# A change to a kernel

A Trainium2 kernel in raw Bass. Each change is traced through the code before it is run; then its result is given, and at the end why.

## The inputs

From the reference program:

~~~python
D_MODEL = 1024
BATCH = 1
SEQ = 512
DEPTH = 2
D_MIX = D_MODEL
D_FF = 4 * D_MODEL
NORM_EPS = 1e-5
SHORT_CONV = 4
ATT_HEAD_DIM = 64
ATT_Q_HEADS = (D_MIX // 2) // ATT_HEAD_DIM
ATT_KV_HEADS = ATT_Q_HEADS // 4
ATT_WINDOW = 128
ROPE_THETA = 500000.0
ROPE_DIM = ATT_HEAD_DIM // 4
ML_HEADS = 4
ML_V_DIM = (D_MIX // 2) // ML_HEADS
ML_QK_DIM = ML_V_DIM // 2
ML_CHUNK = 128
ML_NORM_EPS = 1e-6
SSM_HEAD_DIM = 64
SSM_HEADS = (D_MIX // 2) // SSM_HEAD_DIM
SSM_GROUPS = 2
SSM_STATE = 128
SSM_CHUNK = 128
RW_HEAD_DIM = 64
RW_HEADS = (D_MIX // 2) // RW_HEAD_DIM
RW_DECAY_LORA = 64
RW_AAA_LORA = 64
RW_GATE_LORA = 128
RW_LN_EPS = 64e-5
N_EVEN = (DEPTH + 1) // 2
N_ODD = DEPTH // 2
ATT_Q_W = ATT_Q_HEADS * ATT_HEAD_DIM
ATT_KV_W = ATT_KV_HEADS * ATT_HEAD_DIM
ML_QK_W = ML_HEADS * ML_QK_DIM
ML_V_W = ML_HEADS * ML_V_DIM
EVEN_IN = ATT_Q_W + 2 * ATT_KV_W + 2 * ML_QK_W + 2 * ML_V_W + 2 * ML_HEADS
EVEN_OUT = ATT_Q_W + ML_V_W
SSM_INNER = SSM_HEADS * SSM_HEAD_DIM
~~~

The reference program's inputs, by name, type and shape:

~~~text
x: float32 [1, 512, 1024]
mix_norm: float32 [2, 1024]
mlp_norm: float32 [2, 1024]
w_up: float32 [2, 1024, 4096]
w_down: float32 [2, 4096, 1024]
e_w_in: float32 [1, 1024, 2312]
e_w_out: float32 [1, 1024, 1024]
att_sinks: float32 [1, 8]
ml_conv_w: float32 [1, 4, 512]
ml_conv_b: float32 [1, 512]
ml_i_bias: float32 [1, 4]
ml_f_bias: float32 [1, 4]
ml_norm: float32 [1, 512]
o_w_in: float32 [1, 1024, 3336]
o_w_out: float32 [1, 1024, 1024]
ssm_conv_w: float32 [1, 4, 1024]
ssm_conv_b: float32 [1, 1024]
ssm_dt_bias: float32 [1, 8]
ssm_a_log: float32 [1, 8]
ssm_d: float32 [1, 8]
ssm_norm: float32 [1, 512]
rw_mu: float32 [1, 1792]
rw_w0: float32 [1, 512]
rw_w2: float32 [1, 64, 512]
rw_a0: float32 [1, 512]
rw_a2: float32 [1, 64, 512]
rw_g2: float32 [1, 128, 512]
rw_k_k: float32 [1, 512]
rw_k_a: float32 [1, 512]
rw_r_k: float32 [1, 8, 64]
rw_ln_w: float32 [1, 512]
rw_ln_b: float32 [1, 512]
final_norm: float32 [1024]
~~~

## The kernel

This version passes the check below. Parts that the changes do not touch are left out, as marked.

~~~python
from contextlib import ExitStack
import numpy as np
import concourse.bass as bass
from concourse import mybir
F32 = mybir.dt.float32
F32R = mybir.dt.float32r
ALU = mybir.AluOpType
ACT = mybir.ActivationFunctionType
AX = mybir.AxisListType
P = 128
T = 512
NT = T // P
D = 1024
KT = D // P
FF = 4096
SW = P
# ... lines 17 to 86 left out
        out[name] = at
        at += n
    return out, at
A_AT, A_N = _starts(STACK_A)
B_AT, B_N = _starts(STACK_B)
R_AT, R_N = _starts(ROWS)
E_GATES, E_Q, E_K, E_VA, E_QK, E_V, E_O = 2304, 0, 512, 640, 768, 1280, 1792
GATE_SLOT = E_GATES + 8 - P
EVEN_SLOTS = ([(GATE_SLOT, ("f", "gates"))] + [(E_QK + P * j, ("qk", j)) for j in range(4)]
              + [(E_K, ("k",)), (E_VA, ("f", "v_att"))] + [(E_Q + P * j, ("q", j)) for j in range(4)]
              + [(E_V + P * j, ("f", "v", j)) for j in range(4)] + [(E_O + P * j, ("f", "o", j)) for j in range(4)])
O_Z, O_XBC, O_DT, O_RW = 0, 512, 1536, 1544
RW_FIRST = [12] + list(range(4, 8)) + list(range(4))
RW_LAST = [13] + list(range(8, 12))
ODD_SLOTS = ([(O_DT, ("f", "dt"))] + [(O_RW + P * j, ("rw", j)) for j in RW_FIRST]
# ... lines 102 to 107 stand in the diff
        if j == 0:
            for k in range(KT):
                yield "x", k
            yield "stacks", 0
        if j == 1:
            yield "turn", ("gates",)
        if j == 4:
            yield "soft", 0
        if j == 6:
            yield "cum", 0
            yield "rope", 4
        if j == 7:
            yield "turn", ("v_att",)
        if j == 8:
            yield "dup", 0
            yield "dup", 1
        if j == 9:
            yield "rope", 0
# ... lines 126 to 137 stand in the diff
            yield "att_turn", u - 2
        if u >= 3:
            yield "att_out", u - 3
        if u < 8:
            yield "att_exp", u
        if u < 4:
            yield "g_row", u
        if u == 5:
            yield "m_exp", 0
        if u in (5, 6, 8, 9):
            yield "m_row", (5, 6, 8, 9).index(u)
        if u == 8:
            yield "w_exp", 0
            yield "w_exp", 1
        if u in (9, 10):
            yield "w_exp", u - 7
def odd_front():
# ... lines 155 to 160 left out
    for j in range(len(ODD_SLOTS)):
        yield "slot", j
# ... lines 163 to 165 left out
        for hh in range(first, last):
# ... lines 167 to 201 left out
ARENA = STAGE_AT + 2 * P
class Plan:
# ... lines 204 to 207 left out
    def put(self, *key, bank=None, times=1):
        if bank is None:
            bank = self.next
            self.next = (self.next + 1) % NBANK
        assert key not in self.at, key
        self.at[key] = (bank, self.turns[bank])
        self.turns[bank] += times
def make_plan():
    plan = Plan()
    put = plan.put
    for k in range(KT):
        put("hn", k)
    for layer in range(2):
        if layer == 0:
            for item in even_front():
                kind = item[0]
                if kind == "slot":
                    put(*EVEN_SLOTS[item[1]][1])
                elif kind == "turn":
                    put(*item[1])
                elif kind == "x" and item[1] == KT - 1:
                    put(*item, bank=plan.at["x", 0][0])
                elif kind in ("rope", "dup", "x"):
                    put(*item)
                elif kind == "stacks":
                    put("stack_a")
                    put("stack_b")
                elif kind == "score":
                    put("score", item[1], 0)
                    put("score", item[1], 1)
                elif kind == "att_turn":
                    put("turn", item[1], 0)
                    put("turn", item[1], 1)
                elif kind == "att_out":
                    put("att", item[1])
                elif kind in ("cum", "g_row", "m_row"):
                    put(*item)
            for a in range(2):
                put("k_tok", a)
# ... lines 247 to 252 stand in the diff
                for a in range(2):
                    put("num", n, a)
                if n:
                    for par in range(2):
                        put("inter", n, par)
            for f in range(4):
                put("y_ml", f)
        else:
            for item in odd_front():
                kind = item[0]
                if kind == "slot":
                    put(*ODD_SLOTS[item[1]][1])
                elif kind == "turn":
                    put(*item[1])
                elif kind == "lora":
# ... lines 268 to 291 left out
        for j in range(KT):
            put("out", layer, j, bank=j)
        put("norm", 2 * layer + 1, bank=NBANK - 1)
        for j in range(8):
            put("mlp", layer, j, bank=j, times=8)
    put("norm", 4, bank=3)
    for t in range(NT - 1):
        put("result", t, 0, bank=t)
    for t in range(NT):
        put("result", t, 1, bank=4 + t)
    put("result", NT - 1, 0, bank=0)
    return plan
def trunk(nc, dram, out):
    PLAN = make_plan()
    with ExitStack() as ctx:
# ... lines 307 to 310 left out
        def cut(tile, at, *shape):
            n = int(np.prod(shape))
            v = tile[:, at:at + n]
            if len(shape) == 2:
                v = v.rearrange("p (a b) -> p a b", b=shape[1])
            if len(shape) == 3:
                v = v.rearrange("p (a b c) -> p a b c", b=shape[1], c=shape[2])
            return v
        ps = ctx.enter_context(nc.psum_tensor("ps", [P, NBANK, BANK], F32))
        h_t = sb("h", KT * T)
        y_t = sb("y_mix", KT * T)
# ... lines 322 to 334 left out
        late = sb("late", 2 * KT * T)
# ... lines 336 to 338 left out
        arena = sb("arena", ARENA)
        rms_t = sb("rms", T)[:, :]
        stage_t = sb("relu", 2 * (T + 4))
        relu_t = cut(stage_t, 0, 2, T)
# ... lines 343 to 346 left out
        y_mix = cut(y_t, 0, KT, T)
# ... lines 348 to 369 left out
        w_cut = sem("w_cut")
# ... lines 371 to 390 left out
        def bank(key):
            return ps[:, PLAN.at[key][0], :]
# ... lines 393 to 401 left out
        def drained(eng, *key):
            b, turn = PLAN.at[key]
            eng.wait_ge(bank_free[b], turn + 1)
# ... lines 405 to 410 left out
        for layer in range(2):
            base["in", layer] = n_slots
            n_slots += len(EVEN_SLOTS if layer == 0 else ODD_SLOTS)
# ... lines 414 to 418 left out
        for layer in range(2):
            slot_use += [PLAN.at[key] for _, key in (EVEN_SLOTS if layer == 0 else ODD_SLOTS)]
# ... lines 421 to 423 left out
                slot_use.append((b, t0 + s // 8))
        w_in = [dram["e_w_in"][0], dram["o_w_in"][0]]
        w_out = [dram["e_w_out"][0], dram["o_w_out"][0]]
        pos = [0]
        def take(*shape):
            at = pos[0]
            pos[0] += int(np.prod(shape))
            assert pos[0] <= STAGE_AT, pos[0]
            return cut(arena, at, *shape)
        even_t = take(EVEN_W)
        def even_const(name):
            at, w = EVEN_AT[name]
            return even_t[:, at:at + w]
        x_tok_in = rwkv_raw[:, 0:NT * D].rearrange("p (n d) -> p n d", n=NT)
        qk_raw = rwkv_raw[:, 4096:4096 + 5 * T].rearrange("p (a t) -> p a t", a=5)
# ... lines 439 to 444 stand in the diff
        conv_in = take(4, T + 3)
        conv_out = take(4, T)
        v_ml = take(NT, 4, 129)
        o_gate = take(NT, 512)
        gain_row = o_gate.rearrange("p n d -> p (n d)")[:, 0:D]
        hn_tok = cut(y_t, 0, NT, D)
        att_p = [cut(rwkv_raw, 0, 4, 256), cut(rwkv_raw, 1024, 4, 256),
                 relu_t.rearrange("p a t -> p (a t)").rearrange("p (j k) -> p j k", k=256)]
        att_pt = y_mix[:, 4:, :].rearrange("p (a b) t -> p a b t", a=2)
        k_w = cut(arena, conv_at, NT, 256)
        w_ml = cut(late, 0, 4, 4, P)
        k_keep = cut(rwkv_raw, 0, 2, 512)
        dg = cut(arena, conv_at + 1024, 2, 4 * P)
        mtmp = cut(rwkv_raw, 3072, 2, 4 * P)
        qkw = cut(rwkv_raw, 2048, 2, 4 * P)
        n_sb = cut(rwkv_raw, 4096, 2, 2, 129 * 2)
        c_state = cut(rwkv_raw, 4096 + 1032, NT, 2, 129)
        c_tmp = cut(rwkv_raw, 4096 + 1032 + 1032, 2, 129)
        sm_at = [0]
        def tiny(*shape):
            at = sm_at[0]
            sm_at[0] += int(np.prod(shape))
            assert sm_at[0] <= 640
            return cut(small, at, *shape)
        a_mx, a_nm, a_se, a_rs, a_es, a_l = (tiny(3, 4) for _ in range(6))
        fg, af, lf, li, gg, gmax, cmx, mx, marr, mm, dfa, dfb, wi_arg, em_arg = (tiny(NT, 4) for _ in range(14))
        cumb = tiny(2, 16)
        wgt_arg = tiny(NT, 4)
        dn = tiny(2, 4)
        x_rms = tiny(NT)
        st6 = tiny(4, 6)
        mv = tiny(16, 2)
        raw = cut(rwkv_raw, 0, 14, T + 1)
        xbc = cut(arena, 0, 8, T)
        xs_tok = cut(arena, 0, NT, 512)
        kk_sq = cut(arena, 0, 4, T)
        k_gain = cut(arena, 4 * T, 4, T)
        z_f = cut(arena, 8 * T, 4, T)
        z_tok = cut(arena, 8 * T, NT, 512)
        cum_before = cut(arena, 8 * T, 4, T)
        kk_s = cut(arena, 12 * T, 4, T)
        b_s = cut(arena, 16 * T, 4, T)
        a_s = b_s
        tail = 20 * T
        decay_s = cut(arena, tail, 4, T)
        mats_rk = decay_s
        sub_tok = cut(arena, tail + 4 * T, SUB, SUB)
        kk_norm = cut(arena, tail + 4 * T, T)
        cum_now = cut(y_t, 0, 4, T)
        cum_exp = cut(y_t, 4 * T, 4, T)
        dt_f = cut(y_t, 0, T)
        s_wm = cut(y_t, 0, 2, 4 * P)
        xds = cut(y_t, 1024, 512)
        s_state = cut(y_t, 1536, 512)
        sub_prob = cut(y_t, 2048, SUB, SUB)
        inv_cols = sub_prob
        sub_inv = cut(y_t, 3072, SUB, SUB)
        inv_rows = cut(arena, tail, SUB, SUB)
        xdt = cut(arena, tail + 1024, 512)
        b_tok = cut(arena, tail + 1536, 256)
        a_turned = cut(arena, tail + 1792, P)
        sub_tmp = cut(arena, tail + 2048, 256)
        y_tmp = cut(arena, tail + 2560, 512)
        mats = cut(late, 0, 8, 4, P)
        inv_d, inv_t, inv_p = (cut(late, (4 + j) * 1024, 8, P) for j in range(3))
        inv_q = cut(late, 7168, 8, HALF)
        rhs_sb = cut(late, 7680, 512)
        k_tok, bb_tok = (cut(arena, j * 1024, 2, 512) for j in range(2))
        g_tok = cut(arena, 4 * T, 4, T)
        y_rw = cut(arena, 8 * T, NT, 512)
        s_rw = cut(arena, tail + 1024, 2, 512)
        s_sum = cut(arena, tail + 2048, 512)
        neg_u = cut(arena, tail + 2560, 512)
        t1 = cut(y_t, 3072, 512)
# ... lines 519 to 537 left out
        names = ("att_max att_exp att_probs halo rope_done v_ones conv_ready silu_done soft_e soft_l lf_ready "
                 "g_diag m_diag m_ready wl_ready mexp k_scaled qkw_ready c_ready n_keep hm_done ln_root o_sig "
# ... lines 540 to 544 left out
        S = {n: sem(n) for n in names}
        block = ctx.enter_context(nc.Block())
        @block.sync
        def _(sp):
# ... lines 549 to 563 left out
            def load(n, src):
                if n >= RING:
                    sp.wait_ge(w_cut, PARTS * (n - RING + 1))
                sp.dma_start(raw_w[:, n % RING], src).then_inc(w_full[n % RING], 16)
            for layer in range(2):
                for j, (c0, _) in enumerate(EVEN_SLOTS if layer == 0 else ODD_SLOTS):
# ... lines 570 to 581 left out
                with sp.Fori(0, 4) as i:
                    for s in range(16):
                        sp.wait_ge(w_cut, i * (16 * PARTS) + PARTS * (b0 + s - RING + 1))
                        src = (up[:, :, bass.ds(i * (KT * SW) + s * SW, SW)] if s < 8 else
                               down[:, bass.ds(i * KT, KT), (s - 8) * SW:(s - 7) * SW])
                        sp.dma_start(raw_w[:, (b0 + s) % RING], src).then_inc(w_full[(b0 + s) % RING], 16)
            for t in range(NT):
                for half, made in enumerate(("x_out", "x_out_right")):
                    sp.wait_ge(S[made], t + 1)
                    sp.dma_start(out[0, t * P:(t + 1) * P, half * 512:(half + 1) * 512],
                                 arena[:, t * D + half * 512:t * D + (half + 1) * 512]).then_inc(out_done, 16)
            sp.wait_ge(out_done, 16 * 2 * NT)
        @block.gpsimd
        def _(pool):
            n_stack = 0
            nc.gpsimd.memset(arena[:, STAGE_AT:STAGE_AT + 2 * P], 0.0).then_inc(stack_zero, 1)
            pool.wait_ge(stack_zero, 1)
            for tile, spec, at in ((arena[:, STAGE_AT:STAGE_AT + P], STACK_A, A_AT),
                                   (arena[:, STAGE_AT + P:STAGE_AT + 2 * P], STACK_B, B_AT)):
# ... lines 601 to 608 left out
                step = KT // PARTS
                for q in range(PARTS):
                    ks = slice(q * step, (q + 1) * step)
                    nc.gpsimd.tensor_tensor(w_lo[:, n % CUT, ks], raw_w[:, n % RING, ks],
                                            w_hi[:, n % CUT, ks].bitcast(F32), ALU.subtract).then_inc(w_cut, 1)
            for layer in range(2):
                for n in range(base["in", layer], base["mlp", layer]):
                    pool.wait_ge(w_high, n + 1)
                    low_part(n)
                    if n == base["out", 0] + CUT - 1:
                        pool.wait_ge(S["o_sig"], 1)
                        for t in range(NT):
                            nc.gpsimd.tensor_tensor(o_gate[:, t, :], o_gate[:, t, :], row("ml_norm", 512), ALU.mult
                                                    ).then_inc(S["o_gained"], 1)
                        for t in range(NT - 1):
                            pool.wait_ge(S["o_gained"], t + 1)
                            pool.wait_ge(S["ml_normed"], t + 1)
                            nc.gpsimd.tensor_tensor(o_gate[:, t, :], o_gate[:, t, :],
                                                    w_ml[:, t].rearrange("p h t -> p (h t)"), ALU.mult
                                                    ).then_inc(S["y_ml_gated"], 1)
                    if n == base["out", 1] + CUT - 1:
                        drained(pool, "bonus")
                        for t in range(NT):
                            drained(pool, "g_tok", t)
                        for t in range(NT):
                            drained(pool, "rv_tok", t)
                            if t >= 2:
                                pool.wait_ge(S["y_rw_ready"], t - 1)
                            term = y_term[:, t % 2, :]
                            nc.gpsimd.tensor_tensor(h8(term), h8(v_tok[:, t, :]), over(bon[:, t, :], 2, 64), ALU.mult
                                                    ).then_inc(S["affine_step"], 1)
                            pool.wait_ge(S["affine_step"], 3 * t + 1)
                            nc.gpsimd.tensor_tensor(term, term, row("rw_ln_b", 512), ALU.add
                                                    ).then_inc(S["affine_step"], 1)
                            pool.wait_ge(S["affine_step"], 3 * t + 2)
                            nc.gpsimd.tensor_tensor(term, term, g_tok[:, t, :], ALU.mult
                                                    ).then_inc(S["affine_step"], 1)
# ... lines 646 to 654 left out
        stage_a, stage_b = arena[:, STAGE_AT:STAGE_AT + P], arena[:, STAGE_AT + P:STAGE_AT + 2 * P]
        @block.tensor
        def _(pe):
# ... lines 658 to 660 left out
            def turn(key, parts):
                o = free(pe, *key)
                for j, src in enumerate(parts):
                    ins = nc.tensor.transpose(o[:, j * P:(j + 1) * P], src, ident)
                close(ins, *key)
# ... lines 666 to 676 left out
            def feature_tile(o, slot, hi, lo, cut_by, before=None):
                def pairs(k):
# ... lines 679 to 682 left out
                    return o, (w_hi[:, slot, k, :], w_lo[:, slot, k, :]), (hi[:, k, :], lo[:, k, :])
# ... lines 684 to 686 left out
            def project_in(layer, j):
                n = base["in", layer] + j
                key = (EVEN_SLOTS if layer == 0 else ODD_SLOTS)[j][1]
                close(feature_tile(free(pe, *key), n % CUT, hn_hi, hn_lo, PARTS * n,
                                   before=operand_ready(3 * layer) if j == 0 else None), *key)
# ... lines 692 to 727 left out
            def finish():
# ... lines 729 to 735 left out
                for t in range(NT - 1):
                    o = free(pe, "result", t, 1)
                    for j, src in enumerate(result_parts(t, 1)[:3]):
                        nc.tensor.transpose(o[:, j * P:(j + 1) * P], src, ident)
                pe.wait_ge(squared, n_sums + KT)
                o = bank(("norm", 4))
                for t in range(NT):
                    ins = mm(o[:, t:t + 1], relu_t[:, (KT - 1) % 2, t * P:(t + 1) * P], ones[:, 0:1], start=False,
# ... lines 744 to 746 left out
                for t in range(NT - 1):
                    close(nc.tensor.transpose(bank(("result", t, 1))[:, 3 * P:], result_parts(t, 1)[3], ident),
# ... lines 749 to 751 left out
                for j, src in enumerate(result_parts(NT - 1, 0)):
                    ins = nc.tensor.transpose(bank(("result", NT - 1, 0))[:, j * P:(j + 1) * P], src, ident)
                close(ins, "result", NT - 1, 0)
            def even():
                dup = even_const("dup").rearrange("p (g m) -> p g m", g=2)
                turned = 0
                for item in even_front():
                    kind, u = item[0], item[1]
                    n, g = (u // 2, u % 2) if kind in ("score", "att_out") else (None, None)
                    if kind == "slot":
                        project_in(0, u)
# ... lines 763 to 810 left out
                        close(mm(o[:, 16:32], ones, lf_, start=True, stop=True), "cum", 0)
                    elif kind in ("g_row", "m_row"):
                        pe.wait_ge(S["g_diag" if kind == "g_row" else "m_diag"], u + 1)
                        close(mm(free(pe, kind, u), ones, dg[:, u % 2, :], start=True, stop=True), kind, u)
                pe.wait_ge(S["silu_done"], 4)
                for a in range(2):
                    turn(("k_tok", a), [conv_out[:, 2 + a, n * P:(n + 1) * P] for n in range(NT)])
                for j in range(4):
                    drained(pe, "v", j)
                pe.wait_ge(S["v_ones"], 1)
                for n in range(NT):
                    tok = slice(n * P, (n + 1) * P)
                    for par in range(2):
                        o = free(pe, "qk_st", n, par)
                        r = slice(64 * par, 64 * par + 64)
                        for a in range(2):
# ... lines 827 to 832 stand in the diff
                            o = free(pe, "c_loc", n, a)
                            for par in range(2):
                                ins = mm(o[:, par * 129:(par + 1) * 129], k_w[:, n, a * P:(a + 1) * P],
                                         v_ml[:, n, 2 * a + par, :], start=True, stop=True)
                            close(ins, "c_loc", n, a)
                    pe.wait_ge(S["qkw_ready"], n + 1)
                    for a in range(2):
                        o = free(pe, "num", n, a)
                        for par in range(2):
                            hh = 2 * a + par
                            ins = mm(o[:, par * 129:(par + 1) * 129], qkw[:, n % 2, hh * P:(hh + 1) * P],
                                     v_ml[:, n, hh, :], start=True, stop=True)
                        close(ins, "num", n, a)
                    if n:
                        pe.wait_ge(S["c_ready"], n)
# ... lines 848 to 856 left out
                for f in range(4):
                    turn(("y_ml", f), [o_gate[:, n, f * P:(f + 1) * P] for n in range(NT)])
            def odd():
                for item in odd_front():
# ... lines 861 to 863 left out
                    if kind == "slot":
                        project_in(1, n)
# ... lines 866 to 1095 left out
            for n in range(NT):
                pe.wait_ge(x_normed, n + 1)
                for k in range(KT):
                    ins = nc.tensor.transpose(bank(("hn", k))[:, n * P:(n + 1) * P], hn_tok[:, n, k * P:(k + 1) * P],
# ... lines 1100 to 1108 left out
        def _(act):
# ... lines 1110 to 1115 left out
            def drain(dst, *key, src=None, scale=1.0):
                o = full(act, *key)
                A(dst, o if src is None else src, ACT.Copy, scale=scale).then_inc(free_sem(*key), 1)
# ... lines 1119 to 1121 left out
            def cut_next():
                n = next_slot[0]
                if n == n_slots:
                    return
                next_slot[0] += 1
                act.wait_ge(w_full[n % RING], 16 * (n // RING + 1))
                if n >= CUT:
                    b, turn = slot_use[n - CUT]
                    act.wait_ge(bank_full[b], turn + 1)
                    act.wait_ge(w_cut, PARTS * (n - CUT + 1))
                high_part(n)
            def square(i, k):
# ... lines 1134 to 1136 left out
                A(relu_t[:, k % 2, :], h[:, k, :], ACT.Square).then_inc(squared, 1)
            def norm(i):
# ... lines 1139 to 1141 left out
                A(rms_t, o, ACT.Sqrt, scale=1.0 / D, bias=eps[:, 0:1]).then_inc(free_sem("norm", i), 1)
                if i == 2:
                    A(token_rms, q[:, 0:NT], ACT.Sqrt, scale=1.0 / D, bias=eps[:, 0:1]).then_inc(free_sem("norm_tok"), 1)
            def token_root_mean(n):
                act.wait_ge(x_in[n], 16)
                link(A(h_t[:, n * D:(n + 1) * D], x_tok_in[:, n, :], ACT.Square, accum_out=x_rms[:, n:n + 1]))
                A(x_rms[:, n:n + 1], x_rms[:, n:n + 1], ACT.Sqrt, scale=1.0 / D, bias=eps[:, 0:1]).then_inc(x_root, 1)
            def cut_mixed(turned):
                for k in range(4):
                    A(hid_hi[:, k, :], y_mix[:, k, :], ACT.Copy).then_inc(high, 1)
                for f in range(4):
                    drain(y_mix[:, 4 + f, :], turned, f)
# ... lines 1154 to 1159 left out
            def project_out(layer):
                for k in range(KT):
                    if k < KT - 1:
                        cut_next()
                    drained(act, "out", layer, k)
                    high_gained("mlp_norm", 8 * layer + k)
                    if k == KT - 1:
                        cut_next()
                    square(2 * layer + 1, k)
            def mlp(layer):
                def hidden(i, j):
                    b, t0 = PLAN.at["mlp", layer, j]
                    act.wait_ge(bank_free[b], i * 2 + (t0 + 1))
                    A(relu_t[:, j % 2, :], relu_t[:, j % 2, :], ACT.Square).then_inc(hid_square, 1)
                    act.wait_ge(hid_square, i * 8 + (32 * layer + j + 1))
                    A(hid_hi[:, j, :], relu_t[:, j % 2, :], ACT.Copy).then_inc(hid_high, 1)
# ... lines 1176 to 1193 left out
                for s in range(16):
                    if s < 15:
                        cut_next()
                    if s < 8:
                        hidden(3, s)
                    else:
# ... lines 1200 to 1203 left out
                        if s == 15:
                            cut_next()
# ... lines 1206 to 1209 left out
            cut_next()
            token_root_mean(2)
            token_root_mean(3)
            for k in range(KT):
                o = full(act, "hn", k)
                A(hn_hi[:, k, :], o, ACT.Copy).then_inc(high, 1)
                if k == 3:
                    cut_next()
            def column_block(tile, j):
                return tile[:, :, j * P:(j + 1) * P]
            turned = 0
            f_count = 0
            def drain_feature(key, buf):
                drain(f_tile[:, buf, :], *key)
            for item in even_front():
                kind, u = item
                if kind == "slot":
                    key = EVEN_SLOTS[u][1]
                    if u == 0:
                        for k in range(KT):
                            if k % 2 == 0:
                                drain(h[:, k, :], "x", k)
# ... lines 1232 to 1235 left out
                    elif key[0] == "qk":
                        drain(conv_in[:, key[1], 3:], *key)
                    else:
                        drain(qk_raw[:, key[1] if key[0] == "q" else 4, :], *key)
                    cut_next()
# ... lines 1241 to 1254 left out
                elif kind == "turn" and u[0] == "v":
                    drain(v_ml[:, :, u[1], 0:P], *u, src=bank(u).rearrange("p (n d) -> p n d", n=NT))
                elif kind == "turn" and u[0] == "o":
                    drain(column_block(o_gate, u[1]), *u, src=bank(u).rearrange("p (n d) -> p n d", n=NT))
                elif kind == "dup":
                    act.wait_ge(S["halo"], 3)
                    drain(k_dup[:, u, P:], "dup", u)
                elif kind == "att_exp":
                    b = u % 3
                    act.wait_ge(S["att_max"], u + 1)
                    for j in range(4):
                        A(att_p[b][:, j, :], att_p[b][:, j, :], ACT.Exp, bias=a_nm[:, b, j:j + 1],
                          accum_out=a_rs[:, b, j:j + 1])
                    A(a_es[:, b, :], a_se[:, b, :], ACT.Exp).then_inc(S["att_exp"], 1)
                elif kind == "att_turn":
                    for blk in range(2):
                        drain(att_pt[:, u % 2, blk, :], "turn", u, blk)
                elif kind == "att_out":
                    n, g = u // 2, u % 2
                    o = full(act, "att", u)
                    for par in range(2):
                        r = slice(64 * par, 64 * par + 64)
                        ins = A(y_mix[r, 2 * g:2 * g + 2, n * P:(n + 1) * P],
                                o[r, par * 256:par * 256 + 256].rearrange("p (a t) -> p a t", a=2), ACT.Copy)
                    ins.then_inc(free_sem("att", u), 1)
                elif kind == "soft":
                    act.wait_ge(S["soft_e"], 1)
                    link(A(af, af, ACT.Exp, scale=-1.0))
                    A(af, af, ACT.Ln, bias=1.0).then_inc(S["soft_l"], 1)
                elif kind == "m_exp":
                    act.wait_ge(S["m_ready"], 1)
                    for ap in (dfa, dfb, wi_arg, em_arg, wgt_arg):
                        ins = A(ap, ap, ACT.Exp)
                    ins.then_inc(S["mexp"], 1)
                elif kind == "w_exp":
                    act.wait_ge(S["wl_ready"], u + 1)
                    for j in range(4):
                        ins = A(w_ml[:, u, j, :], mtmp[:, u % 2, j * P:(j + 1) * P], ACT.Exp, bias=gg[:, u, j:j + 1])
# ... lines 1293 to 1305 stand in the diff
                    drain(n_sb[:, n % 2, a, :], "num", n, a, src=bank(("num", n, a))[:, 0:258])
                if n:
                    ml_root(n - 1)
            ml_root(NT - 1)
            for u in range(8):
                drained(act, "att", u)
            cut_mixed("y_ml")
            project_out(0)
            mlp(0)
            def scale_staged(i):
                key = STAGED[i]
                drained(act, *key)
                src, j = stage[:, i % 2, :], key[1]
                if key[0] == "rw":
                    act.wait_ge(S["omu_ready"], 1)
                    A(raw[:, j, 1:], src[:, 3:3 + T], ACT.Copy, scale=omu[:, j:j + 1]).then_inc(S["scaled"], 1)
                else:
                    A(xbc[:, j, :], src[:, 0:T], ACT.Identity, scale=col_a("ssm_conv_w", j), bias=col_a("ssm_conv_b", j)
# ... lines 1324 to 1329 left out
            def gates_of(f):
                o = full(act, "decay", f)
                A(decay_s[:, f, :], o, ACT.Sigmoid, bias=col_b("rw_w0", f)).then_inc(free_sem("decay", f), 1)
                o = full(act, "a", f)
                A(a_s[:, f, :], o, ACT.Sigmoid, bias=col_b("rw_a0", f)).then_inc(free_sem("a", f), 1)
                drained(act, "a", f)
                A(k_gain[:, f, :], a_s[:, f, :], ACT.Identity, scale=col_b("rw_k_a", f), bias=omka[:, f:f + 1]
                  ).then_inc(S["k_gained"], 1)
            def decay_exps(f):
                act.wait_ge(S["cum_args"], f + 1)
                A(cum_exp[:, f, :], cum_now[:, f, :], ACT.Exp, scale=-DECAY_K)
                A(cum_before[:, f, :], cum_before[:, f, :], ACT.Exp, scale=-DECAY_K)
                A(cum_now[:, f, :], cum_now[:, f, :], ACT.Exp, scale=DECAY_K).then_inc(S["cum_exps"], 1)
# ... lines 1343 to 1353 left out
            def ssd_decays(n):
                if n:
                    full(act, "s_loc", n - 1)
                drain(b_tok, "b_tok", n, src=bank(("b_tok", n))[:, 0:256])
                for half in range(2):
                    o = full(act, "a_row", n, half)
                    for j in range(4):
                        c = 8 * n + 4 * half + j
                        ins = A(s_wm[:, half, j * P:(j + 1) * P], o[:, j * P:(j + 1) * P], ACT.Exp, bias=nacum[:, c:c + 1])
# ... lines 1363 to 1368 left out
            for j, (_, key) in enumerate(ODD_SLOTS):
                if j == 0:
                    drain(dt_f, "f", "dt")
                cut_next()
# ... lines 1373 to 1376 left out
                if key[0] == "z":
                    drain(z_f[:, key[1], :], *key)
# ... lines 1379 to 1384 left out
                if j == 2:
                    act.wait_ge(rows_in, 16 * len(ROWS))
                    A(expa, row("ssm_a_log", 8), ACT.Exp)
                    act.wait_ge(S["s_soft_e"], 1)
                    link(A(dta, dta, ACT.Exp, scale=-1.0))
                    A(dta, dta, ACT.Ln, bias=1.0).then_inc(S["s_soft_l"], 1)
# ... lines 1391 to 1401 left out
                if j == 5:
                    decay_exps(2)
                    decay_exps(3)
                    A(e_s, e_a, ACT.Exp, scale=-DECAY_K).then_inc(S["scales"], 1)
                    act.wait_ge(S["acum_args"], 1)
                    A(ea, acum[:, 0, :], ACT.Exp)
                    A(dec, acum[:, 1, :], ACT.Exp)
                    A(ds_, dsx, ACT.Exp).then_inc(S["acum_exps"], 1)
# ... lines 1410 to 1427 left out
                if j == 18:
                    for n in range(NT):
                        full(act, "x_tok", n)
                    for n in range(NT):
                        drain(xs_tok[:, n, :], "x_tok", n)
# ... lines 1433 to 1437 left out
            for n in range(NT):
                A(z_tok[:, n, :], bank(("z_tok", n)), ACT.Silu, scale=token_rms[:, n:n + 1]).then_inc(free_sem("z_tok", n), 1)
            act.wait_ge(S["mixed"], 10)
            A(raw[:, 13, 1:], raw[:, 13, 1:], ACT.Sigmoid).then_inc(S["gd_sig"], 1)
            for n in range(NT):
                full(act, "rv_tok", n)
            for n in range(NT):
                drain(v_tok[:, n, :], "rv_tok", n)
            def ln_root(n):
                act.wait_ge(S["ln2_var"], n + 1)
                A(lnv[:, n, :], lnv[:, n, :], ACT.Sqrt, scale=1.0 / 64, bias=eps[:, 2:3]).then_inc(S["ln2_root"], 1)
# ... lines 1449 to 1455 left out
            def turned(n):
                if n >= 2:
                    full(act, "s_rw", n - 2)
                drain(k_tok[:, n % 2, :], "rk_tok", n)
                drain(bb_tok[:, n % 2, :], "rb_tok", n)
            def fill_inverses(n):
                for i, (src, dst) in enumerate(((inv_cols, inv_t), (inv_rows, inv_d))):
                    act.wait_ge(S["inv_zero"], 2 * n + i + 1)
                    for q in range(P // SUB):
                        rows = slice(q * SUB, (q + 1) * SUB)
                        ins = A(dst[rows, :, rows], src[rows, :, n * 8:n * 8 + 8].rearrange("p c j -> p j c"), ACT.Copy)
                    ins.then_inc(S["inv_filled"], 1)
            for n in range(NT):
                fill_inverses(n)
                if n == 0:
                    for t in range(NT):
                        ssm_squares(t)
                    A(gss, gss, ACT.Sqrt, scale=1.0 / 256, bias=eps[:, 0:1]).then_inc(S["s_root"], 1)
# ... lines 1474 to 1481 left out
                if n == 0:
                    for f in range(4):
                        drain(y_mix[:, f, :], "y_ssm", f)
                    turned(0)
                    for t in range(NT):
                        drain(g_tok[:, t, :], "g_tok", t)
                drain(rhs_sb, "rhs", n)
# ... lines 1489 to 1494 left out
                drain(neg_u, "u", n, scale=-1.0)
                drain(y_rw[:, n, :], "y", n)
# ... lines 1497 to 1503 left out
            A(token_root, o[:, 0:NT], ACT.Sqrt, scale=1.0 / D, bias=eps[:, 0:1]).then_inc(free_sem("norm", 4), 1)
            act.wait_ge(S["root_inverted"], 1)
            for t in range(NT):
                o = full(act, "result", t, 0)
                A(arena[:, t * D:t * D + 512], o, ACT.Copy, scale=token_root[:, t:t + 1]).then_inc(S["x_out"], 1)
        @block.vector
        def _(dve):
# ... lines 1511 to 1516 left out
            def sum_squares(i, k):
                n = KT * (i - 1) + k
                dve.wait_ge(squared, n + 1)
                if k:
                    dve.wait_ge(summed, n)
                    V.tensor_tensor(rms_t, rms_t, relu_t[:, k % 2, :], ALU.add).then_inc(summed, 1)
                else:
                    V.tensor_copy(rms_t, relu_t[:, k % 2, :]).then_inc(summed, 1)
# ... lines 1525 to 1548 left out
            def mlp(layer):
                def hidden(i):
                    for j in range(8):
                        b, t0 = PLAN.at["mlp", layer, j]
                        dve.wait_ge(bank_full[b], i * 2 + (t0 + 1))
                        V.scalar_tensor_tensor(out=relu_t[:, j % 2, :], in0=ps[:, b, :], scalar=0.0, in1=rms_t,
                                               op0=ALU.max, op1=ALU.mult).then_inc(bank_free[b], 1)
                        dve.wait_ge(hid_high, i * 8 + (32 * layer + j + 1))
                        V.tensor_tensor(hid_lo[:, j, :], relu_t[:, j % 2, :], hid_hi[:, j, :].bitcast(F32), ALU.subtract
# ... lines 1558 to 1586 left out
            def conv(dst, src, w, b, i, tiles, signal):
                link(V.tensor_scalar(dst, src[:, 0:T], col_a(w, i), col_a(b, i), ALU.mult, ALU.add))
                for tap in range(1, 4):
                    ins = V.scalar_tensor_tensor(out=dst, in0=src[:, tap:tap + T], scalar=col_a(w, tap * tiles + i),
# ... lines 1591 to 1636 left out
            link(V.tensor_tensor(gg, li, b_, ALU.subtract))
# ... lines 1638 to 1641 left out
            for n in range(2):
                diag(dg[:, n % 2, :], gg[:, n, :], S["g_diag"])
            def gate_maxima(n):
                o = full(dve, "g_row", n).rearrange("p (a t) -> p a t", a=4)
                link(V.tensor_reduce(gmax[:, n, :], o, AX.X, ALU.max))
                V.tensor_tensor(mtmp[:, n % 2, :].rearrange("p (a t) -> p a t", a=4), o, over(const("add_ts"), 1, 4),
                                ALU.add).then_inc(free_sem("g_row", n), 1)
                drained(dve, "g_row", n)
                link(V.tensor_reduce(cmx[:, n, :], mtmp[:, n % 2, :].rearrange("p (a t) -> p a t", a=4), AX.X, ALU.max))
                if n + 2 < NT:
                    diag(dg[:, n % 2, :], gg[:, n + 2, :], S["g_diag"])
            mm_ = mm
            def maxima_tables():
# ... lines 1655 to 1663 left out
                V.tensor_tensor(wgt_arg, gg, gmax, ALU.subtract)
# ... lines 1665 to 1668 left out
            def weight_exponents(n):
# ... lines 1670 to 1672 left out
                V.tensor_tensor(mtmp[:, n % 2, :].rearrange("p (a t) -> p a t", a=4), over(const("add_st"), 1, 4), o,
                                ALU.subtract).then_inc(free_sem("m_row", n), 1)
                drained(dve, "m_row", n)
                dve.sem_inc(S["wl_ready"], 1)
# ... lines 1677 to 1680 left out
            for i in (4, 0, 1, 2, 3):
# ... lines 1682 to 1684 left out
                V.tensor_tensor(relu_t[:, i % 2, :], o, sin, ALU.mult).then_inc(free_sem("rope", i), 1)
                link(V.tensor_tensor(dst, qk_raw[:, i, :], cos, ALU.mult))
                drained(dve, "rope", i)
                V.tensor_tensor(dst, dst, relu_t[:, i % 2, :], ALU.add).then_inc(S["rope_done"], 1)
# ... lines 1689 to 1734 left out
                drained(dve, "k_tok", a)
            kk4 = k_keep.rearrange("p a (n f) -> p n a f", n=NT)
            for n in range(NT):
                for a in range(2):
                    ins = V.scalar_tensor_tensor(
                        out=k_w[:, n, a * P:(a + 1) * P].rearrange("p (b d) -> p b d", b=2),
                        in0=kk4[:, n, a, :].rearrange("p (b d) -> p b d", b=2), scalar=0.125,
                        in1=over(wgt_arg[:, n, 2 * a:2 * a + 2], 2, 64), op0=ALU.mult, op1=ALU.mult)
                    if a == 0:
                        link(ins)
                    else:
                        ins.then_inc(S["k_scaled"], 1)
            def ml_out(n):
                dve.wait_ge(S["ln_root"], n + 1)
                root = mv[:, 4 * n:4 * n + 4, 1]
                link(V.reciprocal(root, root))
                for hh in range(4):
                    j = 4 * n + hh
                    ins = V.tensor_scalar(w_ml[:, n, hh, :], w_ml[:, n, hh, :], mv[:, j, 0:1], mv[:, j, 1:2],
                                          ALU.subtract, ALU.mult)
                ins.then_inc(S["ml_normed"], 1)
                if n == NT - 1:
                    dve.wait_ge(S["ml_normed"], NT)
                    dve.wait_ge(S["o_gained"], NT)
                    V.tensor_tensor(o_gate[:, n, :], o_gate[:, n, :], w_ml[:, n].rearrange("p h t -> p (h t)"), ALU.mult
                                    ).then_inc(S["y_ml_ready"], 1)
            def ml_weights(n):
                dve.wait_ge(S["n_keep"], n + 1)
                for par in range(2):
                    o = full(dve, "qk_st", n, par)[:, 0:256].rearrange("p (a t) -> p a t", a=2)
                    wv = w_ml[:, n].rearrange("p (a b) t -> p b a t", b=2)[:, par]
                    qv = qkw[:, n % 2, :].rearrange("p (a b t) -> p b a t", a=2, b=2)[:, par]
                    if n >= 2 and par == 0:
                        full(dve, "num", n - 2, 1)
                    V.scalar_tensor_tensor(out=qv, in0=o, scalar=0.125, in1=wv, op0=ALU.mult, op1=ALU.mult
                                           ).then_inc(free_sem("qk_st", n, par), 1)
                drained(dve, "qk_st", n, 0)
                drained(dve, "qk_st", n, 1)
                dve.sem_inc(S["qkw_ready"], 1)
                if n < NT - 1:
                    heads = [(a, par, slice(64 * par, 64 * par + 64)) for a in range(2) for par in range(2)]
                    if n:
                        for a, par, r in heads:
                            ins = V.tensor_scalar(c_tmp[r, a, :], c_state[r, n, a, :],
                                                  dfa[r, n, 2 * a + par:2 * a + par + 1], None, ALU.mult)
                        link(ins)
                    for a, par, r in heads:
                        o = full(dve, "c_loc", n, a)[r, 129 * par:129 * (par + 1)]
                        dst, gain = c_state[r, n + 1, a, :], dfb[r, n, 2 * a + par:2 * a + par + 1]
# ... lines 1784 to 1793 left out
            def ml_combine(n):
                drained(dve, "num", n, 0)
                drained(dve, "num", n, 1)
                nn = n_sb[:, n % 2].rearrange("p a (b v) -> p a b v", b=2)
                if n:
                    for par in range(2):
                        o = full(dve, "inter", n, par)[:, 0:258].rearrange("p (a v) -> p a v", a=2)
                        for a in range(2):
                            hh = 2 * a + par
                            ins = V.scalar_tensor_tensor(out=nn[:, a, par, :], in0=o[:, a, :],
                                                         scalar=wi_arg[:, n, hh:hh + 1], in1=nn[:, a, par, :],
                                                         op0=ALU.mult, op1=ALU.add)
                            if a:
                                ins.then_inc(free_sem("inter", n, par), 1)
                    drained(dve, "inter", n, 0)
                    drained(dve, "inter", n, 1)
                den = nn[:, :, :, 128:129].rearrange("p a b v -> p a (b v)")
                d2 = dn[:, n % 2, :].rearrange("p (a b) -> p a b", a=2)
                em = em_arg[:, n, :].rearrange("p (a b) -> p a b", a=2)
                link(V.tensor_scalar(d2, den, -1.0, None, ALU.mult))
                link(V.tensor_tensor(d2, d2, den, ALU.max))
                link(V.tensor_tensor(d2, d2, em, ALU.max))
                link(V.reciprocal(dn[:, n % 2, :], dn[:, n % 2, :]))
                for hh in range(4):
                    ins = V.tensor_scalar(w_ml[:, n, hh, :], nn[:, hh // 2, hh % 2, 0:P], dn[:, n % 2, hh:hh + 1], None,
                                          ALU.mult)
                link(ins)
                for hh in range(4):
                    ins = V.bn_stats(st6[:, hh, :], w_ml[:, n, hh, :])
                link(ins)
                for hh in range(4):
                    ins = V.bn_aggr(mv[:, 4 * n + hh, :], st6[:, hh, :])
                ins.then_inc(S["hm_done"], 1)
                dve.wait_ge(S["hm_done"], n + 1)
            ml_weights(0)
            for n in range(NT):
                if n + 1 < NT:
                    ml_weights(n + 1)
                ml_combine(n)
                if n:
                    ml_out(n - 1)
            ml_out(NT - 1)
            project_out(0)
            norm(1)
            mlp(0)
            norm(2)
            drained(dve, "norm_tok")
            V.reciprocal(token_rms, token_rms).then_inc(S["token_ready"], 1)
# ... lines 1842 to 2152 left out
            for t in range(NT):
                o = full(dve, "result", t, 1)
                V.tensor_scalar(arena[:, t * D + 512:(t + 1) * D], o, token_root[:, t:t + 1], None, ALU.mult
# ... lines 2156 to 2173 left out
~~~

## The check

Each version is built for the chip and then run in the instruction-level simulator with its race detector on. The run must end, and the outputs must be finite and agree with the reference within bounds. A version can fail by a data race, a semaphore race, a deadlock, NaN or inf, wrong values, a read of memory that it has not written, or a refusal by the build. The simulator fills memory that was never written with NaN and refuses most reads of bytes that still belong to an earlier tile.

## Change 1, to the kernel above

~~~diff
--- before.py
+++ after.py
@@ -102,6 +102,8 @@
              + [(O_XBC + P * j, ("xbc", j)) for j in range(8)] + [(O_Z + P * j, ("z", j)) for j in range(4)]
              + [(O_RW + P * j, ("rw", j)) for j in RW_LAST])
 STAGED = [key for _, key in ODD_SLOTS if key[0] in ("rw", "xbc")]
+SLOT_BESIDE = {0: 11, 1: 12, 2: 13, 3: 14, 7: 15, 9: 16}
+SLOT_IN_CHUNK = {0: 17, 1: 18}
 def even_front():
     for j in range(11):
         yield "slot", j
@@ -126,12 +128,12 @@
             yield "rope", 1
     yield "rope", 2
     for u in range(8 + 3):
-        if u < 8:
-            yield "slot", 11 + u
+        if u in SLOT_BESIDE:
+            yield "slot", SLOT_BESIDE[u]
         if u == 0:
             yield "rope", 3
-        if 1 <= u < 9:
-            yield "turn", EVEN_SLOTS[10 + u][1][1:]
+        if u - 1 in SLOT_BESIDE:
+            yield "turn", EVEN_SLOTS[SLOT_BESIDE[u - 1]][1][1:]
         if u < 8:
             yield "score", u
         if 2 <= u < 10:
@@ -247,6 +249,10 @@
             for n in range(NT):
                 for par in range(2):
                     put("qk_st", n, par)
+                if n in SLOT_IN_CHUNK:
+                    put(*EVEN_SLOTS[SLOT_IN_CHUNK[n]][1])
+                if n - 1 in SLOT_IN_CHUNK:
+                    put(*EVEN_SLOTS[SLOT_IN_CHUNK[n - 1]][1][1:])
                 if n < NT - 1:
                     for a in range(2):
                         put("c_loc", n, a)
@@ -439,6 +445,7 @@
         q_rot = qk_raw
         k_rot = rwkv_raw[:, 6656:6656 + T]
         f_tile = cut(rwkv_raw, 2048, 2, T)
+        o_tile = cut(y_t, 2048, 2, T)
         k_dup = take(2, P + T)
         v_dup = take(NT + 1, 2, P)
         conv_at = pos[0]
@@ -827,6 +834,12 @@
                             ins = mm(o[:, a * P:(a + 1) * P], conv_out[r, 2 + a, tok], conv_out[r, a, tok],
                                      start=True, stop=True)
                         close(ins, "qk_st", n, par)
+                    if n in SLOT_IN_CHUNK:
+                        project_in(0, SLOT_IN_CHUNK[n])
+                    if n - 1 in SLOT_IN_CHUNK:
+                        key = EVEN_SLOTS[SLOT_IN_CHUNK[n - 1]][1]
+                        drained(pe, *key)
+                        turn(key[1:], [o_tile[:, n - 1, t * P:(t + 1) * P] for t in range(NT)])
                     if n < NT - 1:
                         pe.wait_ge(S["k_scaled"], n + 1)
                         for a in range(2):
@@ -1293,13 +1306,21 @@
                     ins.then_inc(S["n_keep"], 1)
             for a in range(2):
                 drain(k_keep[:, a, :], "k_tok", a)
-            for j in range(4):
-                drained(act, "o", j)
-            A(o_gate, o_gate, ACT.Sigmoid).then_inc(S["o_sig"], 1)
             def ml_root(n):
                 act.wait_ge(S["hm_done"], n + 1)
                 A(mv[:, 4 * n:4 * n + 4, 1], mv[:, 4 * n:4 * n + 4, 1], ACT.Sqrt, bias=eps[:, 1:2]).then_inc(S["ln_root"], 1)
+            def drain_gate(key):
+                drain(column_block(o_gate, key[1]), *key, src=bank(key).rearrange("p (n d) -> p n d", n=NT))
             for n in range(NT):
+                if n in SLOT_IN_CHUNK:
+                    drain(o_tile[:, n, :], *EVEN_SLOTS[SLOT_IN_CHUNK[n]][1])
+                    cut_next()
+                if n - 1 in SLOT_IN_CHUNK:
+                    drain_gate(EVEN_SLOTS[SLOT_IN_CHUNK[n - 1]][1][1:])
+                if n == 2:
+                    for j in range(4):
+                        drained(act, "o", j)
+                    A(o_gate, o_gate, ACT.Sigmoid).then_inc(S["o_sig"], 1)
                 for a in range(2):
                     if n >= 2:
                         act.wait_ge(S["hm_done"], n - 1)
~~~

### Trace

1. Hunks in order.
 - Tables: `SLOT_BESIDE` puts slots 11-16 at u = 0,1,2,3,7,9; `SLOT_IN_CHUNK` puts 17 and 18 in mLSTM chunks 0 and 1.
 - `even_front`: slot and turn positions follow these tables.
 - `make_plan`: ("f","o",2), ("f","o",3), ("o",2), ("o",3) are placed between `qk_st` and `c_loc`.
 - Buffers: `o_tile` is y_t[2048:3072].
 - PE: `project_in` and a `turn` from `o_tile` inside the chunk loop.
 - ACT: drains into `o_tile`, two `cut_next()`, `drain_gate`, and the sigmoid of `o_gate` moves to n == 2.

2. Slot order. u = 0,1,2,3,7,9 yields 11,12,13,14,15,16, then 17 and 18. Turns fall at u = 1,2,3,4,8,10 as v0..v3, o0, o1; then o2 at n=1 and o3 at n=2. Every slot occurs once and in rising order, so `slot_use`, the loads and `base["in", 0] + j` stay consistent.

3. Does the plan match PE's bank order? Count banks from k_tok as 0,1. Chunk 0: qk_st 2,3; f_o2 4; c_loc 5,6; num 7,0. Chunk 1: qk_st 1,2; f_o3 3; o2 4; c_loc 5,6; num 7,0; inter 1,2. Chunk 2: qk_st 3,4; o3 5; c_loc 6,7; num 0,1; inter 2,3. Chunk 3: qk_st 4,5; num 6,7; inter 0,1. PE issues in exactly this order.

4. Can that order deadlock? In chunk 1, f_o3 needs bank 3 from qk_st(0,1), freed by DVE in `ml_weights(0)`; o2 needs bank 4, freed when ACT drains f_o2 at n=0. In chunk 2, qk_st(2,1) needs bank 4 from o2, which ACT drains at n=1 before num(1). num(2,1) needs bank 1 from inter(1,0), freed in `ml_combine(1)`; that follows `ml_weights(2)`, whose c_loc(2) PE has already issued. In chunk 3, qk_st(3,1) needs bank 5 from o3, drained by ACT at n=2. No cycle appears.

5. Does Pool stall ACT's cuts? The two printed early cuts suggest CUT = 2. The cut after slot 18 is then slot 20 = `base["out", 0] + CUT - 1`. Pool does that low part and then waits for `o_sig`, which ACT raises at n=2 without needing a later low part. `drained(act, "o", j)` precedes the sigmoid, and o3 was drained just above it. This path is live.

6. `o_tile` aliases. `att_pt[:, 0]` is y_mix 4 and 5, the same y_t[2048:3072]. Its last reader is att_out(6), issued by PE at u=9. ACT writes `o_tile` only after `full` of f_o2, and matmuls complete in program order. Later, y_ml drains to y_mix 4,5 after their own banks are full, which follows the o2 and o3 turns. `drained(pe, *key)` covers the transpose's read. `f_tile` shares bytes with `qkw`, but its last turn (o1, u=10) precedes qk_st(0,0), for which DVE waits. These aliases hold.

7. Which bytes do the delayed projections read? `project_in` reads `hn_hi` and `hn_lo`. They used to be finished at u=7 and now must live through u=9 and chunks 0 and 1. Their definitions lie in omitted lines, so their place must be bounded from the printed sizes.

8. Could `hn_hi` and `hn_lo` have private storage? Bytes per partition: h 16384, y_mix 16384, late 32768, rwkv_raw at least 14*513*4 = 28728, arena at least 13312*4 = 53248, rms 2048, relu 4128. Sum 153688. Cut weights hi and lo with CUT 2 take 16384, raw weights with RING at least 2 take 8192, small takes 2560: 180824. A private hn pair of 2*8*512*4 = 32768 gives 213592, above the usable bytes (the Trainium skill's SBUF page gives about 208 KiB). So hn shares a printed buffer. During the odd slots, arena and rwkv_raw hold xbc, z_f, raw and the like, y_t holds the cum tiles and `s_wm`, and h is the residual. Only `late`, whose size is exactly 2*KT*T, remains.

9. Could `late` be the hid pair instead? `cut_mixed` writes `hid_hi[:, 0:4]` right after ACT's last `ml_root` and the att drains, while DVE's `ml_out(3)` still reads `w_ml[:, 3]` = late[1536:2048]. If `hid_hi` opened `late`, the passing version would race. The old schedule agrees with hn: m_row 0 and 1 came at u=5,6, yet w_exp 0 and 1 both waited until u=8, just after the last slot at u=7. The layout remains an inference, though a tight one.

10. Run the collision. At u=8 ACT executes `A(w_ml[:, u, j, :], mtmp[...], ACT.Exp, ...)` for u=0,1, writing late[0:1024], which is hn_hi k=0,1 if hn_hi opens the buffer. Slot 16 is issued by PE at u=9 and reads every k. Slots 17 and 18 read after w_exp 2 and 3 have also overwritten late[1024:2048].

11. Does any wait order w_exp 0,1 against slot 16? Before w_exp, ACT waits for PE work up to u=8 and for `wl_ready`; it does not wait for f_o1. On PE's side, f_o1's bank: backwards come m_row2, att5, turn6 twice, o0, att4, and turn(5,1) and turn(5,0). Eight back is turn(5,0), drained by ACT at u=7 (step u=7, before w_exp). The weight waits refer to the cut done after slot 14. The m_diag path is partly omitted, but the printed `weight_exponents(n)` and m_row uses for n=2 show no wait for w_exp before slot 16. The write and the read are unordered. Previously ACT had drained f_o3 at u=7 first, which ordered them.

12. Even if the order happened to be fixed, on a chip slots 16-18 would multiply exp values as activations, giving a wrong o gate. The unordered access is met first, at u=8/9.

13. Forecast: counts, banks and `o_tile` hold, but moving slots 16-18 past w_exp leaves PE reading hn bytes that ACT overwrites through `w_ml`. A data race should be reported; wrong values are the runner-up. The remaining doubt is the unprinted placement of hn.

Verdict before the run: it fails with a data race (chance of passing: 15 in 100).

### Result

The version failed with a data race.

~~~text
RaceCondition: Single-core race (core 0)
WRITE(late) without proper synchronization with prior op READ(hn_hi) which is PE instruction #595, but this WRITE is only synchronized with PE instructions through #593.
Prior Instruction I-1933 :  PE Matmult wait:S[w_cut]>=65 out=[dt.float32@ps_set+1536:[[4096, 128], [1, 512]]] in=[dt.float32r@hn_hi_set:[[4096, 128], [1, 512]], dt.float32r@w_hi_set:[[2048, 128], [1, 128]]] start_tensor_calc=True stop_tensor_calc=False tile_size=(128, 128) tile_position=(0, 0) 
Current Instruction I-7638 : ACT Activation wait:S[wl_ready]>=1 out=[dt.float32@late_set:[[8192, 128], [1, 128]]] in=[dt.float32@rwkv_raw_set+3072:[[7182, 128], [1, 128]], dt.float32@small_set+136:[[640, 128], [1, 1]], 1, 0] func=ActivationFunctionType.Exp 
~~~

## Trying a fix

Steps 10 and 11 found it: wait 65 fits slot 16's first part (4*16+1), and w_exp 0's write to `late` is ordered only through #593. `w_ml` needs other bytes: `att_p[0]` and `att_p[1]`, free after turns 6 and 7; `k_keep` moves to `relu_t`.

~~~diff
--- before.py
+++ after.py
@@ -460,6 +460,6 @@
         att_pt = y_mix[:, 4:, :].rearrange("p (a b) t -> p a b t", a=2)
         k_w = cut(arena, conv_at, NT, 256)
-        w_ml = cut(late, 0, 4, 4, P)
-        k_keep = cut(rwkv_raw, 0, 2, 512)
+        w_ml = cut(rwkv_raw, 0, 4, 4, P)
+        k_keep = relu_t
         dg = cut(arena, conv_at + 1024, 2, 4 * P)
         mtmp = cut(rwkv_raw, 3072, 2, 4 * P)
~~~

ACT drains turn 6 before w_exp 0 and 1, and turn 7 before w_exp 2 and 3, so both halves of rwkv_raw[0:2048] are free. The ranges at 2048 and above are untouched. `relu_t` last served tile 5 and is next written in `project_out`. No space or count changes. The risk is a left-out line that uses `relu_t` or those bytes in the chunks; it seems small. Chance of passing: 84 in 100.

The patched version passed the check.

The run confirms that the reported race is gone and that no other fault shows in the simulator; the patched version was not run on a chip.

The patch cures the fault: slots 16 to 18 keep their new places and read an operand that `w_ml` no longer covers. No wait was added, and the printed lines show nothing given up. The `k_keep` move was not tested alone, but its drains would otherwise overwrite `w_ml` 0 and 1.

## Why change 1 failed

The rule, from the message: a write must be ordered after an earlier read of the same bytes. Before the change, ACT's drain of slot 18 at u=7 ordered every projection ahead of `w_exp`.

A chip would be harmed: the Trainium skill's overview calls unsynchronised access a real hazard. Slot 18 follows c_loc(0), hence `k_scaled`, which follows ACT's k_tok drains and so every `w_exp`; it would read exponentials (not run).

The trace in hindsight. The forecast was right, and steps 8 to 11 decided it by the true cause. Step 10 overclaims with "Slots 17 and 18 read after w_exp 2 and 3": slot 18 does, through `k_scaled`, but slot 17 precedes c_loc(0). Its bank's previous user is att 6, drained at u=9 before w_exp 2, so no printed line orders slot 17 behind w_exp 2 and 3.

The placement of `hn_hi` rested on left-out lines and a space sum. That sum recounts to 213592 against about 208 KiB, and the message confirms the alias. CUT = 2 in step 5 was a guess; `w_hi_set` with step 2048 = 2*8*128 confirms it. Step 11's eight-back count to turn(5,0) recounts correctly. Step 12 holds on a chip for slots 17 and 18, which read after `w_exp` 0 and 1, but overclaims for slot 16: an order fixed the other way, with its reads ahead of `w_exp` 0, would give slot 16 the right operand.

To carry over. When reads are moved later in a schedule, list every tile that reuses their operand's bytes and check that its first write is still ordered after the last moved read. Where the operand's declaration is not in view, a byte total can show that it must share storage.
